# A change to a kernel

A Trainium2 kernel in Tile. Each change is traced through the code before it is run; then its result is given, and at the end why.

## The inputs

From the reference program:

~~~python
D_MODEL = 1024
BATCH = 1
SEQ = 2048
DEPTH = 1
SSM_WIDTH = D_MODEL // 2
SSM_GROUP = 16
SSM_GROUPS = SSM_WIDTH // SSM_GROUP
SSM_STATE = 64
ATTN_HEADS = 8
ATTN_HEAD_DIM = 64
ATTN_WIDTH = ATTN_HEADS * ATTN_HEAD_DIM
Q_BLOCK = 128
LN_EPS = 1e-5
DEEPNORM_ALPHA = (2.0 * DEPTH) ** 0.25
DEEPNORM_BETA = (8.0 * DEPTH) ** -0.25
IN_SPLITS = (SSM_WIDTH, SSM_WIDTH, ATTN_WIDTH, ATTN_WIDTH, ATTN_WIDTH, ATTN_HEADS,
             ATTN_WIDTH, D_MODEL, D_MODEL)
IN_COLS = sum(IN_SPLITS)
kernel_name = "hybrid_s5_fox_gated_deepnorm"
~~~

The reference program's inputs, by name, type and shape:

~~~text
x: float32 [1, 2048, 1024]
c: float32 [1, 1024]
w_ada: float32 [1, 1024, 3072]
b_ada: float32 [1, 3072]
w_in: float32 [1, 1024, 5128]
b_f: float32 [1, 8]
lam_re: float32 [1, 32, 64]
lam_im: float32 [1, 32, 64]
log_dt: float32 [1, 32]
ssm_b_re: float32 [1, 32, 64, 16]
ssm_b_im: float32 [1, 32, 64, 16]
ssm_c_re: float32 [1, 32, 16, 64]
ssm_c_im: float32 [1, 32, 16, 64]
ssm_d: float32 [1, 512]
w_glu: float32 [1, 512, 1024]
w_proj_ssm: float32 [1, 512, 1024]
w_proj_attn: float32 [1, 512, 1024]
w_out: float32 [1, 1024, 1024]
ln_g: float32 [1, 1024]
ln_b: float32 [1, 1024]
~~~

## The kernel

This version passes the check below. Parts that the changes do not touch are left out, as marked.

~~~python
from contextlib import ExitStack
import concourse.bass as bass
import concourse.tile as tile
from concourse import mybir
from concourse._compat import with_exitstack
from concourse.masks import make_identity
F32 = mybir.dt.float32
F32R = mybir.dt.float32r
I32 = mybir.dt.int32
AF = mybir.ActivationFunctionType
ALU = mybir.AluOpType
AX = mybir.AxisListType
PSUM = bass.MemoryType.PSUM
S = 2048
D = 1024
NW = 4
WT = 512
KD = D // 128
NG = 32
GH = 16
CL = 8
NCH = S // CL
CW = WT // CL
NH = 8
DH = 64
ALPHA = 2.0 ** 0.25
EPS = 1e-5
NEG = 1.0e30
PI_2 = 1.5707963267948966
PI_A = 1.5703125
PI_B = 4.837512969970703e-4
PI_C = 7.549790126404332e-8
PKN = 163
C_XS, C_ZS, C_Q, C_K, C_V, C_F, C_ZA, C_GS, C_GA = 0, 512, 1024, 1536, 2048, 2560, 2568, 3080, 4104
class Model:
    LAT = 70.0
    def __init__(self):
        self.t = dict(pe=0.0, dve=0.0, act=0.0, pool=0.0, sp=0.0, dma=0.0)
        self.wr, self.ac = {}, {}
        self.slots, self.count = {}, {}
        self.held = []
    def tile(self, pool, shape, dtype, tag=None, bufs=1, name=None):
        if tag is None:
            return pool.tile(shape, dtype, name=name)
        n = self.count.get((id(pool), tag), 0)
        self.count[id(pool), tag] = n + 1
        key = (id(pool), tag, n % bufs)
        old = self.slots.get(key)
        if old is not None:
            self.settle((), (old,))
        t = pool.tile(shape, dtype, tag=tag, bufs=bufs, name=name)
        self.slots[key] = t.tensor.name
        self.ac[t.tensor.name] = {"sp" if e == "in" else e: end for e, end in self.ac.get(old, {}).items()}
        return t
    @staticmethod
    def aps(kw):
        rd, wt = [], []
        for k, v in kw.items():
            if isinstance(v, bass.AP) and v.space != bass.MemoryType.DRAM:
                (wt if k in ("out", "accum_out") else rd).append(v.tensor.name)
        return rd, wt
# ... lines 62 to 101 left out
        by = n * o.shape[0] * 4
# ... lines 103 to 118 left out
    def settle(self, rd, wt):
        for h in [h for h in self.held if any(n in h[2] for n in rd) or any(n in h[1] or n in h[2] for n in wt)]:
            if h in self.held:
                self.release(h)
    def release(self, h):
        self.held.remove(h)
        h[3]()
    def flush(self, now):
        for h in [h for h in self.held if h[0] <= now]:
            self.release(h)
    def merge(self, streams):
        live = [[g, 0.0] for g in streams]
        def pump(e):
            try:
                e[1] = next(e[0])
            except StopIteration:
                live.remove(e)
# ... lines 136 to 152 left out
class Engine:
    def __init__(self, model, name, eng):
        self.m, self.name, self.eng = model, name, eng
    def __getattr__(self, op):
        fn = getattr(self.eng, op)
        def call(**kw):
            self.m.settle(*self.m.aps(kw))
            self.m.run(self.name, op, kw)
            return fn(**kw)
        return call
    def when(self, **kw):
        d = self.m.deps(self.name, kw)
        return d if self.name in ("pe", "sp") else max(d, self.m.t[self.name])
    def soon(self, op, **kw):
        yield self.when(**kw)
        getattr(self, op)(**kw)
    def later(self, op, **kw):
        rd, wt = self.m.aps(kw)
        self.m.settle(rd, wt)
        self.m.held.append((self.m.deps(self.name, kw), rd, wt, lambda: getattr(self, op)(**kw)))
@with_exitstack
def hybrid_layer(ctx: ExitStack, tc: tile.TileContext, x, c, w_ada, b_ada, w_in, b_f, lam_re, lam_im,
# ... lines 175 to 177 left out
    M = Model()
    T = M.tile
    pe, dve, act, pool, sp = (Engine(M, n, e) for n, e in (
        ("pe", nc.tensor), ("dve", nc.vector), ("act", nc.scalar), ("pool", nc.gpsimd), ("sp", nc.sync)))
    def scratch(name, shape):
        if scr is not None and name in scr:
            return scr[name]
        return nc.dram_tensor(name, shape, F32, kind="Internal").ap()
    x_sc = scratch("x_sc", (512, CL, NCH))
    y_sc = scratch("y_sc", (512, CL, NCH))
# ... lines 188 to 197 left out
    h_sc = scratch("h_sc", (512, S))
    ms_sc = scratch("ms_sc", (D, S))
    oz_sc = scratch("oz_sc", (512, S))
    def pl(es, name, bufs=1, **kw):
        return es.enter_context(tc.tile_pool(name=name, bufs=bufs, reuse_waits="tile", **kw))
    def pround(o, i):
        pool.tensor_scalar(out=o, in0=i, scalar1=1.0, scalar2=1.0, op0=ALU.mult, op1=ALU.mult)
    def f32(t):
        return t.bitcast(F32)
# ... lines 207 to 209 left out
    ident = const.tile([128, 128], F32, name="ident")
    maskb = const.tile([128, 128], F32, name="maskb")
    mods = const.tile([128, 24], F32, name="mods")
    cact = const.tile([128, KD], F32, name="cact")
    bt = const.tile([128, 24], F32, name="bt")
# ... lines 215 to 222 left out
    fz = stg.tile([128, 16, 8], F32, name="fz")
    bfb = stg.tile([128, 8], F32, name="bfb")
    utp = pl(esl, "ut01")
    uh = [[utp.tile([128, WT], F32R, name=f"uh{w}_{k}") for k in range(KD)] for w in range(2)]
    ul = [[utp.tile([128, WT], F32R, name=f"ul{w}_{k}") for k in range(KD)] for w in range(2)]
# ... lines 228 to 231 left out
    def ps_tile(n=[0]):
        n[0] += 1
        tag, bufs = (("acc", 1) if n[0] % 4 == 0 else ("sc", 3))
        return T(psp, [128, 512], F32, tag=tag, bufs=bufs, name="pp")
    def pt_tile():
        return T(psp, [128, 512], F32, tag="pt", bufs=2, name="pt")
    def bg_tile():
        return T(psp, [128, 512], F32, tag="bg", bufs=2, name="bg")
    def load_wide(col, n):
        raw = T(wpa, [128, KD, 264], F32, tag="raw", bufs=1, name="raw")
        sp.later("dma_start", out=raw[:, :, 0:n], in_=w_in2[:, col:col + n].rearrange("(k p) n -> p k n", p=128))
        return raw
    def split_wide(raw, n):
        hi = T(wpa, [128, KD, 264], F32R, tag="hi", bufs=2, name="hi")
        lo = T(wpa, [128, KD, 264], F32R, tag="lo", bufs=2, name="lo")
        for k0 in range(0, KD, 2):
            s = (slice(None), slice(k0, k0 + 2), slice(0, n))
            pround(hi[s], raw[s])
            pool.tensor_sub(out=lo[s], in0=raw[s], in1=f32(hi[s]))
        return hi, lo
# ... lines 252 to 265 left out
    done = dict(ln=[0] * NW, mods=False, tr=0, xl=4, lo=0)
    def until(f):
        return lambda: 0.0 if f() else None
    def modulation():
        cth = adp.tile([128, KD], F32, name="cth")
        acc = adp.tile([128, 2 * D], F32, name="acc")
# ... lines 272 to 287 left out
    def column_sums(acc, n, c0):
        for g in range(n // 512):
            ps = ps_tile()
            yield pe.when(out=ps, in_=acc)
            for i in range(4):
                pe.transpose(out=ps[:, i * 128:(i + 1) * 128], in_=acc[:, (4 * g + i) * 128:(4 * g + i + 1) * 128],
                             identity=ident)
            o = mods[:, c0 + 4 * g:c0 + 4 * g + 4]
            dve.tensor_reduce(out=o, in_=ps.rearrange("p (a b) -> p a b", b=128), axis=AX.X, op=ALU.add)
        e = c0 + n // 128
        dve.tensor_add(out=mods[:, c0:e], in0=mods[:, c0:e], in1=bt[:, c0:e])
    def load_ada(k):
        wt = T(adp, [128, 2 * D], F32, tag="wada", bufs=4, name="wada")
        sp.later("dma_start", out=wt, in_=w_ada[0][k * 128:(k + 1) * 128, 0:2 * D])
        wts.append(wt)
    wts, xq, lo_q = [], [], []
    def load_x(i):
        xt = T(lnp, [128, D], F32, tag="xt", bufs=5, name="xt")
        sp.later("dma_start", out=xt, in_=x2[i * 128:(i + 1) * 128, :])
        xq.append(xt)
# ... lines 308 to 330 left out
    def modulated():
        for u in range(8):
# ... lines 333 to 335 left out
            for k2 in range(0, KD, 2):
# ... lines 337 to 344 left out
                if u >= 4 and len(uh) < 4:
                    esad.close()
                    utq = pl(esl, "ut23")
                    for w_ in range(2, 4):
                        uh.append([utq.tile([128, WT], F32R, name=f"uh{w_}_{k}") for k in range(KD)])
                        ul.append([utq.tile([128, WT], F32R, name=f"ul{w_}_{k}") for k in range(KD)])
# ... lines 351 to 376 left out
        raw = load_wide(C_XS + 256, 256)
        yield sp.when(out=raw)
        ws.append(split_wide(raw, 256))
        wx = [(ws[0], 0), (ws[0], 128), (ws[1], 0), (ws[1], 128)]
        raw = load_wide(C_V, 256)
# ... lines 382 to 430 left out
    sp.dma_start(out=cact, in_=c[0].rearrange("(k p) -> p k", p=128))
# ... lines 432 to 434 left out
    sp.dma_start(out=bt, in_=b_ada[0].rearrange("(k p) -> p k", p=128))
    for k in range(4):
        load_ada(k)
    sp.dma_start(out=bfb, in_=b_f.to_broadcast([128, 8]))
# ... lines 439 to 441 left out
    def load_narrow(col):
        raw = T(wpb, [128, KD, 128], F32, tag="raw", bufs=2, name="raw")
        sp.later("dma_start", out=raw, in_=w_in2[:, col:col + 128].rearrange("(k p) n -> p k n", p=128))
        return raw
    def split_narrow(raw):
        hi = T(wpb, [128, KD, 128], F32R, tag="hi", bufs=2, name="hi")
        lo = T(wpb, [128, KD, 128], F32R, tag="lo", bufs=2, name="lo")
        for k0 in (0, 4):
            pround(hi[:, k0:k0 + 4], raw[:, k0:k0 + 4])
            pool.tensor_sub(out=lo[:, k0:k0 + 4], in0=raw[:, k0:k0 + 4], in1=f32(hi[:, k0:k0 + 4]))
        return hi, lo
    def projections():
        jobs = []
        for kind, col, n in (("k", C_K, 4), ("q", C_Q, 4), ("zs", C_ZS, 4), ("za", C_ZA, 4),
                             ("gs", C_GS, 8), ("ga", C_GA, 8)):
            for m in range(n):
                jobs.append((kind, m, col + 128 * m))
        raws = {2: load_narrow(jobs[2][2]), 3: load_narrow(jobs[3][2])}
        ws = {2: split_narrow(raws.pop(2))}
        for j, (kind, m, col) in enumerate(jobs):
# ... lines 462 to 467 left out
            for w in range(NW):
                ps = ps_tile()
                for kt in range(KD):
                    a, b = hi[:, kt, c0:c0 + 128], lo[:, kt, c0:c0 + 128]
                    yield pe.when(out=ps, a=a, b=b)
                    pe.matmul(out=ps, lhsT=a, rhs=uh[w][kt], start=(kt == 0), stop=False)
                    pe.matmul(out=ps, lhsT=a, rhs=ul[w][kt], start=False, stop=False)
                    pe.matmul(out=ps, lhsT=b, rhs=uh[w][kt], start=False, stop=(kt == KD - 1))
                if w == 0 and j + 1 in raws:
                    ws[j + 1] = split_narrow(raws.pop(j + 1))
                tk = slice(w * WT, (w + 1) * WT)
                if kind in "qk":
                    sc = 0.125 if kind == "q" else 1.0
                    dst = q_sc if kind == "q" else k_sc
                    st = T(stg, [128, 2, 512], F32, tag="st", bufs=2, name="st")
                    act.activation(out=st[:, 0].bitcast(F32R), in_=ps, func=AF.Copy, scale=sc)
                    dve.scalar_tensor_tensor(out=st[:, 1].bitcast(F32R), in0=ps, scalar=sc, in1=st[:, 0],
                                             op0=ALU.mult, op1=ALU.subtract)
                    sp.later("dma_start", out=dst[:, m * 128:(m + 1) * 128, tk].rearrange("a c t -> c a t"), in_=st)
                else:
                    st = T(stg, [128, 2, 512], F32, tag="st", bufs=2, name="st")
                    act.activation(out=st[:, 0], in_=ps, func=AF.Tanh, scale=0.5)
                    dst = {"za": za_sc, "zs": zs_sc, "gs": gs_sc, "ga": ga_sc}[kind]
                    if kind[0] == "z":
                        dve.scalar_tensor_tensor(out=st[:, 1], in0=st[:, 0], scalar=1.0, in1=ps, op0=ALU.add,
                                                 op1=ALU.mult)
                    sp.later("dma_start", out=dst[m * 128:(m + 1) * 128, tk], in_=st[:, int(kind[0] == "z")])
            if j == 1:
                M.flush(float("inf"))
# ... lines 497 to 499 left out
    def forget_bias():
        with ExitStack() as es:
# ... lines 502 to 504 left out
            ab, e, s, s2, r = (fp.tile([128, n], F32, name=f"f{i}") for i in range(5))
            yield from act.soon("activation", out=ab, in_=z, func=AF.Abs)
            yield from act.soon("activation", out=e, in_=ab, func=AF.Exp, scale=-1.0)
            yield from dve.soon("tensor_scalar", out=s, in0=e, scalar1=2.0, scalar2=None, op0=ALU.add)
            dve.reciprocal(out=s, in_=s)
# ... lines 510 to 519 left out
            one = fp.tile([8, 512], F32, name="fone")
            nc.vector.memset(one, 1.0)
            prev = None
            for w in range(NW):
# ... lines 524 to 527 left out
                row = fp.tile([8, 512], F32, name=f"frow{w}")
                kw = dict(out=row, data0=one, data1=ps[0:8, :], op0=ALU.mult, op1=ALU.add,
                          initial=0.0 if prev is None else prev[:, 511:512])
                yield from dve.soon("tensor_tensor_scan", **kw)
                sp.later("dma_start", out=f_sc[:, w * WT:(w + 1) * WT], in_=row)
                prev = row
            yield sp.when(in_=prev)
            M.flush(float("inf"))
    def gate():
        with ExitStack() as es:
            gp = pl(es, "gp", side="right")
            acc = gp.tile([128, D], F32, name="gacc")
            for k in range(KD):
                wt = T(gp, [128, D], F32, tag="wg", bufs=2, name="wg")
                yield sp.when(out=wt)
# ... lines 543 to 550 left out
            dve.tensor_scalar(out=mods[:, 16:24], in0=mods[:, 16:24], scalar1=1.0 / 16.0, scalar2=None, op0=ALU.mult)
            sp.later("dma_start", out=gt_sc[0].rearrange("(k p) -> p k", p=128), in_=mods[:, 16:24])
    def ssm_params():
        with ExitStack() as es:
            p0 = pl(es, "spp", side="right")
            pk = p0.tile([128, NG, PKN], F32, name="pk")
            uv = p0.tile([128, 4, NG], F32, name="uv")
# ... lines 558 to 560 left out
            def t32():
                n_t[0] += 1
                return p.tile([32, 64], F32, name=f"t32_{n_t[0]}")
            lr, li = t32(), t32()
            ldt = p.tile([32, 1], F32, name="ldt")
            sp.dma_start(out=lr, in_=lam_re[0])
            sp.dma_start(out=li, in_=lam_im[0])
            sp.dma_start(out=ldt, in_=log_dt[0].rearrange("(g o) -> g o", o=1))
            yield from act.soon("activation", out=ldt, in_=ldt, func=AF.Exp)
            mag, arg = t32(), t32()
            act.activation(out=mag, in_=lr, func=AF.Exp, scale=ldt)
            dve.tensor_scalar(out=arg, in0=li, scalar1=ldt, scalar2=None, op0=ALU.mult)
            def rnd(o, i, scale):
                dve.tensor_scalar(out=o, in0=i, scalar1=scale, scalar2=12582912.0, op0=ALU.mult, op1=ALU.add)
                dve.tensor_scalar(out=o, in0=o, scalar1=-12582912.0, scalar2=None, op0=ALU.add)
# ... lines 576 to 585 left out
            def horner(o, co):
                dve.tensor_scalar(out=o, in0=r2, scalar1=co[0], scalar2=co[1], op0=ALU.mult, op1=ALU.add)
                for k in co[2:]:
                    dve.tensor_mul(out=o, in0=o, in1=r2)
                    dve.tensor_scalar(out=o, in0=o, scalar1=k, scalar2=None, op0=ALU.add)
# ... lines 591 to 601 left out
            def lin(o, p0_, q0, p1, q1, sub):
                dve.tensor_mul(out=a, in0=p0_, in1=q0)
                dve.tensor_mul(out=b, in0=p1, in1=q1)
                (dve.tensor_sub if sub else dve.tensor_add)(out=o, in0=a, in1=b)
# ... lines 606 to 609 left out
            NP = 21
            Q = p.tile([32, NP, 128], F32, name="Qp")
# ... lines 612 to 635 left out
            def put(o, t, s_lo, s_hi):
                for hf, s in ((0, s_lo), (1, s_hi)):
                    dve.tensor_scalar(out=o[:, hf * 64:(hf + 1) * 64], in0=t, scalar1=s, scalar2=None, op0=ALU.mult)
# ... lines 639 to 647 left out
            Z = p.tile([32, 2, 128], F32, name="Zp")
            put(Z[:, 0, :], cr, 1.0, 1.0)
            put(Z[:, 1, :], ci, -1.0, 1.0)
            for i0 in range(0, NP + 2, 12):
# ... lines 652 to 654 left out
                for i in range(n):
                    src = Q[:, i0 + i, :] if i0 + i < NP else Z[:, i0 + i - NP, :]
                    pe.transpose(out=ps[:, i * 32:(i + 1) * 32], in_=src, identity=ident[0:32, 0:32])
                for i in range(n):
                    q = i0 + i
                    o = pk[:, :, 128 + q] if q < 19 else uv[:, q - 19, :]
                    src = ps[:, i * 32:(i + 1) * 32]
                    yield from act.soon("activation", out=o, in_=src, func=AF.Copy)
                    if q < 8 or 9 <= q < 17:
                        act.activation(out=pk[:, :, 154 - q if q < 8 else 171 - q], in_=src, func=AF.Copy)
            esq.close()
            with ExitStack() as es2:
                pb = pl(es2, "spb", side="right")
                bs = pb.tile([128, NG, GH], F32, name="bs")
                bw = pb.tile([128, NG, GH], F32, name="bw")
                t1 = pb.tile([128, NG, GH], F32, name="t1")
                yield sp.when(out=bs)
                for src, o1, o2 in ((ssm_b_re, bs[0:64], bw[64:128]), (ssm_b_im, bs[64:128], bw[0:64])):
                    for o in (o1, o2):
                        sp.dma_start(out=o, in_=src[0].rearrange("g p h -> p g h"))
                crb = uv[:, 2, :].unsqueeze(2).to_broadcast([128, NG, GH])
                cib = uv[:, 3, :].unsqueeze(2).to_broadcast([128, NG, GH])
# ... lines 677 to 681 left out
                for o, (a_, b_) in ((2, (ssm_c_re, ssm_c_im)), (3, (ssm_c_im, ssm_c_re))):
                    cn = T(pb, [128, 4, 128], F32, tag="cn", bufs=1, name="cn")
                    yield sp.when(out=cn)
                    for src, hf in ((a_, 0), (b_, 1)):
                        sp.dma_start(out=cn[:, :, hf * 64:(hf + 1) * 64],
                                     in_=src[0].rearrange("(t g) h p -> (g h) t p", t=4))
                    ps = pt_tile()
                    yield pe.when(out=ps, in_=cn)
                    for t in range(4):
                        pe.transpose(out=ps[:, t * 128:(t + 1) * 128], in_=cn[:, t, :], identity=ident)
                    act.activation(out=pk[:, :, o * 16:(o + 1) * 16],
                                   in_=ps.rearrange("p (g h) -> p g h", h=GH), func=AF.Copy)
            ta_ = [p0.tile([128, NG, 8], F32, name=f"ta{i}") for i in range(2)]
            u_ = [p0.tile([128, NG], F32, name=f"u{i}") for i in range(2)]
            for cc, ss in ((64, 80), (96, 112)):
# ... lines 697 to 699 left out
                n = 1
                while n < 16:
                    ub = uv[:, 0, :].unsqueeze(2).to_broadcast([128, NG, n])
                    vb = uv[:, 1, :].unsqueeze(2).to_broadcast([128, NG, n])
# ... lines 704 to 721 left out
    def side():
        yield until(lambda: done.get("wide"))
        yield from forget_bias()
        yield from gate()
        yield from ssm_params()
        p = sq["p"] = pl(esss, "ssp", side="right")
        sq["dsk"] = p.tile([16, NG], F32, name="dsk")
        sp.dma_start(out=sq["dsk"], in_=ssm_d[0].rearrange("(g h) -> h g", h=GH))
        sq["kp"] = p.tile([16, 2, 240], F32, name="kp")
        nc.gpsimd.memset(sq["kp"], 0.0)
        sq["sign"] = p.tile([128, 1], F32, name="sgn")
# ... lines 733 to 739 left out
    def stage_l():
        yield until(lambda: sq["ready"])
        p = sq["p"]
        for g in range(NG):
            yield until(lambda: sq["c"] >= g - 3 and sq["x"] >= g - 1)
            pk = T(p, [128, PKN], F32, tag="pk", bufs=4, name="pkg")
            xr = T(p, [128, NCH], F32, tag="xr", bufs=2, name="xr")
            yield sp.when(out=pk, b=xr)
            sp.dma_start(out=pk, in_=pk_sc[g])
            sp.dma_start(out=xr, in_=x_sc[g * GH:(g + 1) * GH].rearrange("h j c -> (h j) c"))
            sq["st"][g] = dict(pk=pk, xr=xr)
    def stage_a():
        yield until(lambda: sq["ready"])
        p, sign = sq["p"], sq["sign"]
        for g in range(NG):
            yield until(lambda: g in sq["st"] and sq["b"] >= g)
            d = sq["st"][g]
            pk = d["pk"]
            ar, ai = pk[:, 128:137], pk[:, 137:146]
            def bc(t, n):
                return t.unsqueeze(2).to_broadcast([128, n, GH])
            def bm(t, n):
                return t.unsqueeze(1).to_broadcast([128, n, GH])
            def gj(t):
                return t.unsqueeze(1).to_broadcast([128, GH, CL])
            def gh(t):
                return t.unsqueeze(2).to_broadcast([128, GH, CL])
            G = T(p, [128, GH, CL], F32, tag="G", bufs=1, name="G")
            t1 = T(p, [128, GH, CL], F32, tag="t1", bufs=1, name="t1")
            CA = T(p, [128, 9, GH], F32, tag="CA", bufs=1, name="CA")
            t2 = T(p, [128, 9, GH], F32, tag="t2", bufs=1, name="t2")
# ... lines 771 to 793 left out
    def stage_b():
        for g in range(NG):
            yield until(lambda: sq["a"] > g and sq["d"] >= g - 1)
            p, d = sq["p"], sq["st"][g]
            ps = bg_tile()
# ... lines 799 to 803 left out
            xl = T(p, [128, NCH], F32R, tag="xl", bufs=2, name="xl")
            yield from act.soon("activation", out=xh, in_=d["xr"], func=AF.Copy)
            so = d["CA"][:, 1:9, :].rearrange("p t h -> p h t")
            ohv, olv = (t.rearrange("p (h t) -> p h t", t=CL) for t in (oh, ol))
            yield pe.when(out=ps, a=d["pk"], b=d["CA"], c=d["G"])
            pe.matmul(out=ps[0:16, 0:128], lhsT=d["pk"][:, 0:16],
# ... lines 810 to 813 left out
            kd = T(p, [16, 128], F32, tag="kd", bufs=1, name="kd")
            act.activation(out=ih, in_=ps[:, 128:256], func=AF.Copy)
            act.activation(out=ohv, in_=so, func=AF.Copy)
            yield dve.when(in_=ps)
            dve.tensor_copy(out=kd, in_=ps[0:16, 0:128])
# ... lines 819 to 829 left out
            tx = T(p, [128, 2, 128], F32, tag="tx", bufs=1, name="tx")
            for j in range(CL):
                o = (CL - 1 - j) * 16
                sp.later("dma_start", out=tx[j:128:CL], in_=k_[:, :, o:o + 128])
            d["tx"] = tx
            sq["b"] = g + 1
            yield until(lambda: sq["t"] > g)
    def stage_t():
        for g in range(NG):
            yield until(lambda: g in sq["st"] and "tx" in sq["st"][g] and sq["d"] >= g - 1)
            p, d = sq["p"], sq["st"][g]
            TT = T(p, [128, 2, 128], F32R, tag="T", bufs=2, name="T")
            tx = d["tx"]
            yield from act.soon("activation", out=TT.rearrange("p a (h t) -> p a t h", h=GH),
                                in_=tx.rearrange("p a (t h) -> p a t h", h=GH), func=AF.Copy)
            d["t"] = (TT[:, 0, :], TT[:, 1, :])
            sq["t"] = g + 1
    def mm3(ps, a, b, start, stop):
        pe.matmul(out=ps, lhsT=a[0], rhs=b[0], start=start, stop=False)
        pe.matmul(out=ps, lhsT=a[0], rhs=b[1], start=False, stop=False)
        pe.matmul(out=ps, lhsT=a[1], rhs=b[0], start=False, stop=stop)
    def swap(o, i):
        yield act.when(out=o, in_=i)
        for a, b in ((0, 64), (64, 0)):
            act.activation(out=o[a:a + 64, :], in_=i[b:b + 64, :], func=AF.Copy)
    def stage_c():
        for g in range(NG):
            yield until(lambda: g in sq["st"] and "x" in sq["st"][g] and "tables" in sq["st"][g])
            p, d = sq["p"], sq["st"][g]
            ps = bg_tile()
            U = ps[:, 0:NCH]
# ... lines 861 to 875 left out
    def stage_r():
        for g in range(NG):
            yield until(lambda: g in sq["st"] and "g" in sq["st"][g])
            p, d = sq["p"], sq["st"][g]
            n = NCH - 1
# ... lines 881 to 891 left out
            sq["r"] = g + 1
            yield from act.soon("activation", out=sh[:, 1:NCH], in_=m1[:, 0:n], func=AF.Copy)
            yield from dve.soon("tensor_sub", out=sl[:, 1:NCH], in0=m1[:, 0:n], in1=f32(sh[:, 1:NCH]))
            d["s"] = (sh, sl)
    def stage_d():
        for g in range(NG):
            yield until(lambda: g in sq["st"] and "s" in sq["st"][g] and "t" in sq["st"][g])
            p, d = sq["p"], sq["st"][g]
            ps = bg_tile()
            Y = ps[:, 0:NCH]
# ... lines 902 to 907 left out
            y2 = T(p, [128, NCH], F32, tag="y2", bufs=2, name="y2")
            yield from act.soon("activation", out=q2, in_=Y, func=AF.Square, scale=0.044715 ** 0.5)
            yield from dve.soon("scalar_tensor_tensor", out=q2, in0=q2, scalar=1.0, in1=Y, op0=ALU.add, op1=ALU.mult)
            yield from act.soon("activation", out=q2, in_=q2, func=AF.Tanh, scale=0.7978845608028654)
            yield from dve.soon("scalar_tensor_tensor", out=y2, in0=q2, scalar=1.0, in1=Y, op0=ALU.add, op1=ALU.mult)
            sp.later("dma_start", out=y_sc[g * GH:(g + 1) * GH].rearrange("h t c -> (h t) c"), in_=y2)
            sq["e"] = g + 1
    at = dict(k={}, v={}, f={}, n=0, q={}, qr=0)
    rounds = [(h, p_) for h in range(NH) for p_ in range(8)]
    RING = 6
    def load_keys():
        h, j = divmod(at["n"], 4)
        at["n"] += 1
        ks = T(at["p"], [128, 512], F32R, tag="ks", bufs=RING, name="ks")
        vs = T(at["p"], [128, 4, 128], F32R, tag="vs", bufs=RING, name="vs")
        fb = T(at["p"], [128, 512], F32, tag="fb", bufs=RING, name="fb")
        tk = slice(j * 512, (j + 1) * 512)
        for a in range(2):
            sp.dma_start(out=f32(ks[a * 64:(a + 1) * 64]), in_=k_sc[a, h * 64:(h + 1) * 64, tk])
        sp.dma_start(out=fb, in_=f_sc[h:h + 1, tk].to_broadcast([128, 512]))
        sp.dma_start(out=f32(vs), in_=v_sc[h, tk, :].rearrange("(n p) e -> p n e", p=128))
        at["k"][h, j], at["v"][h, j], at["f"][h, j] = ks, vs, fb
    def load_q():
        r = at["qr"]
        at["qr"] += 1
        h, p_ = rounds[r]
        qd = T(at["p"], [128, 2, 256], F32R, tag="qd", bufs=3, name="qd")
        for hf in range(2):
            sp.dma_start(out=f32(qd[hf * 64:(hf + 1) * 64]),
                         in_=q_sc[:, h * 64:(h + 1) * 64, p_ * 256:(p_ + 1) * 256].rearrange("a d t -> d a t"))
        at["q"][r] = qd
    esat, esb = ExitStack(), ExitStack()
    def pools():
        nonlocal atp, bgp
        yield until(lambda: done.get("ssm"))
        if stop >= 2:
            at["p"] = pl(esat, "atin", side="right")
            load_keys()
            load_q()
            load_q()
            load_keys()
        yield until(lambda: done.get("proj"))
        M.flush(float("inf"))
        eswb.close()
        esl.close()
        if stop < 2:
            return
        bgp = pl(esb, "bgp")
        atp = pl(esat, "atp", side="right")
        done["at"] = done["bg"] = True
    atp = bgp = None
    NCK = 24
    WR = 10
    ck = dict(tiles={}, used=0, loaded=0)
    def weight_chunks():
        order = [(w_glu, 4 + i // 2 if i % 2 == 0 else i // 2) for i in range(8)]
        order += [(w_proj_ssm, i) for i in range(8)] + [(w_proj_attn, i) for i in range(8)]
        yield until(lambda: done.get("bg"))
        for n, (src, i) in enumerate(order):
            yield until(lambda: n < WR or n - WR in ck["free"])
            raw = T(bgp, [128, 4, 128], F32, tag="wraw", bufs=2, name="wraw")
            yield sp.when(out=raw)
            sp.dma_start(out=raw, in_=src[0][:, i * 128:(i + 1) * 128].rearrange("(k p) n -> p k n", p=128))
            hi = T(bgp, [128, 4, 128], F32R, tag="wh", bufs=WR, name="wh")
            lo = T(bgp, [128, 4, 128], F32R, tag="wl", bufs=WR, name="wl")
            yield from pool.soon("tensor_scalar", out=hi, in0=raw, scalar1=1.0, scalar2=1.0, op0=ALU.mult,
                                 op1=ALU.mult)
            yield from pool.soon("tensor_sub", out=lo, in0=raw, in1=f32(hi))
            ck["tiles"][n] = (hi, lo)
    ck["free"] = set()
    def mm4(ps, n, bh, bl, o=slice(None)):
        hi, lo = ck["tiles"][n]
        for kt in range(4):
            yield until(lambda: len(bl) > kt)
            yield pe.when(out=ps, a=hi, b=lo, c=bh[kt], d=bl[kt])
            pe.matmul(out=ps, lhsT=hi[:, kt, :], rhs=bh[kt][:, o], start=(kt == 0), stop=False)
            pe.matmul(out=ps, lhsT=hi[:, kt, :], rhs=bl[kt][:, o], start=False, stop=False)
            pe.matmul(out=ps, lhsT=lo[:, kt, :], rhs=bh[kt][:, o], start=False, stop=(kt == 3))
    act_in = {}
    def inputs():
        yield until(lambda: done.get("bg"))
        for kind in ("y", "h", "o") if stop > 2 else ("y", "h"):
            for w in range(NW):
                if kind == "h":
                    yield until(lambda: w < done.get("glu", 0))
                if kind == "o":
                    yield until(lambda: done.get("oz", 0) >= w + 1)
                hs, lq = [], []
                act_in[kind, w] = (hs, lq)
                tk = slice(w * WT, (w + 1) * WT)
                for kt in range(4):
                    rv = T(bgp, [128, WT], F32, tag="yr", bufs=2, name="yr")
                    r = slice(kt * 128, (kt + 1) * 128)
                    if kind == "y":
                        rv = rv.rearrange("p (t c) -> p t c", t=CL)
                        src = y_sc[r, :, w * CW:(w + 1) * CW]
                    else:
                        src = (h_sc if kind == "h" else oz_sc)[r, tk]
                    yield sp.when(out=rv)
                    sp.dma_start(out=rv, in_=src)
                    yield until(lambda: done.get("used", 0) >= len(act_in) - 2)
                    hi = T(bgp, [128, WT], F32R, tag="bh", bufs=8, name="bh")
                    lo = T(bgp, [128, WT], F32R, tag="bl", bufs=8, name="bl")
                    hv, lv = hi, lo
                    if kind == "y":
                        hv, lv = (t.rearrange("p (c t) -> p t c", t=CL) for t in (hi, lo))
                    yield from pool.soon("tensor_scalar", out=hv, in0=rv, scalar1=1.0, scalar2=1.0, op0=ALU.mult,
                                         op1=ALU.mult)
                    yield from pool.soon("tensor_sub", out=lv, in0=rv, in1=f32(hi).rearrange("p (c t) -> p t c", t=CL)
                                         if kind == "y" else f32(hi))
                    hs.append(hi)
                    lq.append(lo)
    sides, side_q = [], []
    def load_side():
        kind, w, m = sides.pop(0)
        zt = T(bgp, [128, 512], F32, tag="zt", bufs=3, name="zt")
        r = slice(m * 128, (m + 1) * 128)
        if kind == "o":
            tk = slice(w * 256, (w + 1) * 256)
            sp.later("dma_start", out=zt[:, 0:256], in_=ga_sc[r, tk])
            sp.later("dma_start", out=zt[:, 256:512], in_=ms_sc[r, tk])
        else:
            sp.later("dma_start", out=zt, in_=(zs_sc if kind == "y" else gs_sc)[r, w * WT:(w + 1) * WT])
        side_q.append(zt)
    def next_side():
        while sides and len(side_q) < 2:
            if sides[0][0] == "o" and (done.get("used", 0) < 8 or stop < 3):
                break
            load_side()
        return side_q.pop(0)
    def background():
        sides.extend([("y", w, m) for w in range(NW) for m in range(4)] +
                     [("h", w, m) for w in range(NW) for m in range(8)] +
                     [("o", u, m) for u in range(8) for m in range(8)])
        for w in range(NW):
            yield until(lambda: ("y", w) in act_in)
            bh, bl = act_in["y", w]
            tk = slice(w * WT, (w + 1) * WT)
            for m in range(4):
                zt = next_side()
                pb, pa = bg_tile(), bg_tile()
                yield until(lambda: 2 * m + 1 in ck["tiles"])
                yield from mm4(pb, 2 * m, bh, bl)
                yield from mm4(pa, 2 * m + 1, bh, bl)
                if w == NW - 1:
                    ck["free"] |= {2 * m, 2 * m + 1}
                th = T(bgp, [128, 512], F32, tag="th", bufs=2, name="th")
                act.activation(out=th, in_=pb, func=AF.Tanh, scale=0.25)
                yield dve.when(out=th)
                dve.scalar_tensor_tensor(out=th, in0=th, scalar=1.0, in1=pa, op0=ALU.add, op1=ALU.mult)
                yield from pool.soon("tensor_mul", out=th, in0=th, in1=zt)
                sp.later("dma_start", out=h_sc[m * 128:(m + 1) * 128, tk], in_=th)
            done["used"] = done.get("used", 0) + 1
            M.flush(float("inf"))
            done["glu"] = w + 1
        for w in range(NW):
            yield until(lambda: ("h", w) in act_in)
            bh, bl = act_in["h", w]
            tk = slice(w * WT, (w + 1) * WT)
            for m in range(8):
                zt = next_side()
                ps = bg_tile()
                yield until(lambda: 8 + m in ck["tiles"])
                yield from mm4(ps, 8 + m, bh, bl)
                if w == NW - 1:
                    ck["free"].add(8 + m)
                yield dve.when(out=zt, in_=zt)
                dve.scalar_tensor_tensor(out=zt, in0=zt, scalar=1.0, in1=ps, op0=ALU.add, op1=ALU.mult)
                sp.later("dma_start", out=ms_sc[m * 128:(m + 1) * 128, tk], in_=zt)
            done["used"] += 1
            if w == NW - 1:
                M.flush(float("inf"))
        if stop < 3:
            return
        yield until(lambda: "fin" in done)
        fin = done["fin"]
        for u in range(8):
            w, o = u // 2, slice((u % 2) * 256, (u % 2) * 256 + 256)
            yield until(lambda: ("o", w) in act_in)
            bh, bl = act_in["o", w]
            mg[u] = []
            for m in range(8):
                zt = next_side()
                gt, mt = zt[:, 0:256], zt[:, 256:512]
                ps = bg_tile()
                yield until(lambda: 16 + m in ck["tiles"] and 8 * u + m - MR < done.get("mused", 0))
                yield from mm4(ps[:, 0:256], 16 + m, bh, bl, o)
                mh = T(fin, [128, 256], F32R, tag="mh", bufs=MR, name="mh")
                ml = T(fin, [128, 256], F32R, tag="ml", bufs=MR, name="ml")
                yield dve.when(out=gt, in_=gt)
                dve.scalar_tensor_tensor(out=gt, in0=gt, scalar=1.0, in1=ps[:, 0:256], op0=ALU.add, op1=ALU.mult)
                dve.tensor_add(out=mt, in0=mt, in1=gt)
                yield from act.soon("activation", out=mh, in_=mt, func=AF.Copy)
                yield from dve.soon("tensor_sub", out=ml, in0=mt, in1=f32(mh))
                mg[u].append((mh, ml))
            if u % 2:
                done["used"] += 1
    MR = 12
    mg = {}
    box = {}
    exps = []
    def scores():
        fds = {}
        yield until(lambda: done.get("at"))
        def diag(r):
            h, p_ = rounds[r]
            fd = T(atp, [128, 2, 128], F32, tag="fd", bufs=3, name="fd")
            o = (p_ % 2) * 256
            pool.tensor_add(out=fd, in0=at["f"][h, p_ // 2][:, o:o + 256].rearrange("p (b k) -> p b k", b=2),
                            in1=maskb.unsqueeze(1).to_broadcast([128, 2, 128]))
            fds[r] = fd
        for r, (h, p_) in enumerate(rounds):
            yield until(lambda: done.get("tt", 0) >= r - 2)
            if at["qr"] < min(r + 3, len(rounds)):
                load_q()
            if at["n"] < 4 * NH and at["n"] <= 4 * h + p_ // 2 + 2 and (at["n"] - RING) // 4 < (done.get("tt", 0)) // 8:
                load_keys()
            yield until(lambda: (h, p_ // 2) in at["k"] or keys_wait(r))
            if r not in fds:
                diag(r)
            qd = at["q"].pop(r)
            srow = T(atp, [128, 2, S], F32, tag="srow", bufs=3, name="srow")
            mx = T(atp, [128, 2, 5], F32, tag="mx", bufs=3, name="mx")
# ... lines 1131 to 1136 left out
            for qb in range(2):
                i = 2 * p_ + qb
                slot = 0
                for b in range(nb):
# ... lines 1141 to 1148 left out
                    for c0, c1, bias in ((0, off, fb[:, 0:max(off, 1)]), (off, off + 128, fds[r][:, qb, :])):
                        if c1 > c0 and c1 <= 512:
                            dve.tensor_tensor_reduce(out=srow[:, qb, 512 * b + c0:512 * b + c1], in0=ps[:, c0:c1],
                                                     in1=bias, scale=1.0, scalar=-3.0e38, op0=ALU.subtract,
# ... lines 1153 to 1155 left out
                if qb == 0:
                    nc.gpsimd.memset(srow[:, 0, 128 * (i + 1):128 * (i + 2)], 0.0)
                exps.append((r, qb, i, srow, nm, ls, li, lb))
                if qb == 0 and r + 1 < len(rounds) and (rounds[r + 1][0], rounds[r + 1][1] // 2) in at["f"]:
                    diag(r + 1)
            done["qk"] = r + 1
    def keys_wait(r):
        if (at["n"] - RING) // 4 < done.get("tt", 0) // 8 or at["n"] < RING:
            load_keys()
        return rounds[r][0] * 4 + rounds[r][1] // 2 < at["n"]
    def exponentials():
        while True:
            yield lambda: 0.0 if exps or done.get("qk", 0) == len(rounds) else None
            if not exps:
                return
            r, qb, i, srow, nm, ls, li, lb = exps.pop(0)
            v = srow[:, qb, 0:128 * (i + 1)]
            yield from act.soon("activation", out=v, in_=v, func=AF.Exp, bias=nm[:, qb:qb + 1],
                                accum_out=ls[:, qb:qb + 1])
            if qb:
# ... lines 1176 to 1179 left out
    def weights_times_v():
        for r, (h, p_) in enumerate(rounds):
            yield until(lambda: r in box)
            srow, lb = box.pop(r)
            za = T(atp, [64, 256], F32, tag="za", bufs=2, name="za")
            sp.dma_start(out=za, in_=za_sc[h * 64:(h + 1) * 64, p_ * 256:(p_ + 1) * 256])
            nt = p_ + 1
            pend, t, acc, first = [], 0, None, True
            pt = None
            while t < nt or pend:
                rt = rp = None
                if t < nt and len(pend) < 3:
                    if pt is None:
                        pt = pt_tile().rearrange("p (a b) -> p a b", a=2)
                    rt = pe.when(out=pt, in_=srow)
                if pend:
                    if acc is None:
                        acc = T(psp, [128, 512], F32, tag="acc", bufs=1, name="acc")
                    rp = pe.when(out=acc, a=pend[0][1], b=pend[0][2], c=lb)
                r_ = min(v for v in (rt, rp) if v is not None)
                yield r_
                if rp is None or (rt is not None and rt <= rp):
                    for kt in range(2):
                        for qb in range(2):
                            o = (2 * t + kt) * 128
                            pe.transpose(out=pt[:, kt, qb * 128:(qb + 1) * 128], in_=srow[:, qb, o:o + 128],
                                         identity=ident)
                    ph = T(atp, [128, 2, 256], F32R, tag="ph", bufs=3, name="ph")
                    plo = T(atp, [128, 2, 256], F32R, tag="pl", bufs=3, name="pl")
                    act.activation(out=ph, in_=pt, func=AF.Copy)
                    dve.tensor_sub(out=plo, in0=pt, in1=f32(ph))
                    pend.append((t, ph, plo))
                    t += 1
                    pt = None
                    if t == nt:
                        done["tr"] = r + 1
                else:
                    t_, ph, plo = pend.pop(0)
                    if first:
                        for qb in range(2):
                            pe.transpose(out=acc[0:64, 256 + qb * 128:256 + (qb + 1) * 128], in_=lb[:, qb, :],
                                         identity=ident)
                        first = False
                    for kt in range(2):
                        v = at["v"][h, t_ // 2][:, 2 * (t_ % 2) + kt, :]
                        pe.matmul(out=acc[:, 0:256], lhsT=v, rhs=ph[:, kt, :], start=(t_ == 0 and kt == 0), stop=False)
                        pe.matmul(out=acc[:, 0:256], lhsT=v, rhs=plo[:, kt, :], start=False,
                                  stop=(t_ == nt - 1 and kt == 1))
            done["tt"] = r + 1
            tmp = T(atp, [64, 256], F32, tag="ot", bufs=2, name="ot")
            o = T(atp, [64, 256], F32, tag="oo", bufs=2, name="oo")
            act.activation(out=tmp, in_=acc[64:128, 0:256], func=AF.Copy)
            yield dve.when(in_=tmp)
            dve.tensor_add(out=tmp, in0=acc[0:64, 0:256], in1=tmp)
            dve.tensor_mul(out=o, in0=tmp, in1=acc[0:64, 256:512])
            pool.tensor_mul(out=o, in0=o, in1=za)
            sp.later("dma_start", out=oz_sc[h * 64:(h + 1) * 64, p_ * 256:(p_ + 1) * 256], in_=o)
        M.flush(float("inf"))
        esat.close()
        done["oz"] = NW
    def output():
        yield until(lambda: done.get("oz", 0) == NW)
        fin = pl(ctx_r, "fin")
        done["fin"] = fin
        wo = [[fin.tile([128, KD, 512], F32R, name=f"wo{a}{i}") for i in range(2)] for a in "hl"]
        rows = [fin.tile([128, D], F32, name=n) for n in ("gtb", "lgb", "lbb")]
        for i in range(2):
            for k in range(KD):
                raw = T(fin, [128, 512], F32, tag="wor", bufs=2, name="wor")
                yield sp.when(out=raw)
                sp.dma_start(out=raw, in_=w_out[0][k * 128:(k + 1) * 128, i * 512:(i + 1) * 512])
                yield from act.soon("activation", out=wo[0][i][:, k], in_=raw, func=AF.Copy)
                yield from dve.soon("tensor_sub", out=wo[1][i][:, k], in0=raw, in1=f32(wo[0][i][:, k]))
        for t, src in zip(rows, (gt_sc, ln_g, ln_b)):
            sp.dma_start(out=t, in_=src.to_broadcast([128, D]))
        gtb, lgb, lbb = rows
        done["rows"] = lgb, lbb
        for u in range(8):
            for i in range(2):
                t0 = u * 256 + i * 128
                xt = T(fin, [128, D], F32, tag="xt", bufs=1, name="xt3")
                rt = T(fin, [128, D], F32, tag="rt", bufs=2, name="rt3")
                sp.later("dma_start", out=xt, in_=x2[t0:t0 + 128, :])
                o = slice(i * 128, (i + 1) * 128)
                for hf in range(2):
                    cs = slice(hf * 512, (hf + 1) * 512)
                    ps = T(psp, [128, 512], F32, tag="sc", bufs=3, name="po")
                    for kt in range(KD):
                        yield until(lambda: u in mg and len(mg[u]) > kt)
                        mh, ml = mg[u][kt]
                        yield pe.when(out=ps, a=mh, b=ml, c=wo[0][hf], d=wo[1][hf])
                        pe.matmul(out=ps, lhsT=mh[:, o], rhs=wo[0][hf][:, kt, :], start=(kt == 0), stop=False)
                        pe.matmul(out=ps, lhsT=mh[:, o], rhs=wo[1][hf][:, kt, :], start=False, stop=False)
                        pe.matmul(out=ps, lhsT=ml[:, o], rhs=wo[0][hf][:, kt, :], start=False, stop=(kt == KD - 1))
                        if i and hf:
                            done["mused"] = done.get("mused", 0) + 1
                    dve.tensor_mul(out=rt[:, cs], in0=ps, in1=gtb[:, cs])
                    dve.scalar_tensor_tensor(out=rt[:, cs], in0=xt[:, cs], scalar=ALPHA, in1=rt[:, cs],
                                             op0=ALU.mult, op1=ALU.add)
                tails.append((t0, rt))
    tails = []
    ctx_r = ExitStack()
    def tail():
        for n in range(16):
            yield until(lambda: tails)
            t0, rt = tails.pop(0)
            fin = done["fin"]
            st = T(fin, [128, 2, 6], F32, tag="st3", bufs=2, name="st3")
            mv = T(fin, [128, 1, 2], F32, tag="mv3", bufs=2, name="mv3")
            for hf in range(2):
                yield from dve.soon("bn_stats", out=st[:, hf, :], in_=rt[:, hf * 512:(hf + 1) * 512])
            dve.bn_aggr(out=mv[:, 0, :], in_=st)
            rs, nm = yield from rstd_of(fin, mv, 1)
            lgb, lbb = done["rows"]
            for hf in range(2):
                c = slice(hf * 512, (hf + 1) * 512)
                yield from dve.soon("scalar_tensor_tensor", out=rt[:, c], in0=rt[:, c], scalar=mv[:, 0, 0:1],
                                    in1=lgb[:, c], op0=ALU.subtract, op1=ALU.mult)
                yield from dve.soon("scalar_tensor_tensor", out=rt[:, c], in0=rt[:, c], scalar=rs, in1=lbb[:, c],
                                    op0=ALU.mult, op1=ALU.add)
                sp.later("dma_start", out=out[0, t0:t0 + 128, c], in_=rt[:, c])
    streams = [side(), stage_d(), stage_r(), stage_c(), stage_t(), stage_b(), stage_a(), stage_l(), pools()]
    if stop >= 2:
# ... lines 1303 to 1312 left out
_INS = ['x', 'c', 'w_ada', 'b_ada', 'w_in', 'b_f', 'lam_re', 'lam_im', 'log_dt', 'ssm_b_re', 'ssm_b_im',
        'ssm_c_re', 'ssm_c_im', 'ssm_d', 'w_glu', 'w_proj_ssm', 'w_proj_attn', 'w_out', 'ln_g', 'ln_b']
_OUTS = [((1, S, D), 'float32')]
def kernel(**inputs):
# ... lines 1317 to 1323 left out
    for name in _INS:
        a = _np.ascontiguousarray(inputs[name])
        arrays[f"in_{name}_dram"] = a
        args.append(nc.dram_tensor(f"in_{name}_dram", a.shape, _mybir.dt.from_np(a.dtype), kind="ExternalInput").ap())
    for i, (shape, dtype) in enumerate(_OUTS):
        dt = _mybir.dt.from_np(_np.dtype(dtype))
        args.append(nc.dram_tensor(f"out_{i}_dram", shape, dt, kind="ExternalOutput").ap())
# ... lines 1331 to 1335 left out
~~~

## The check

Each version is built for the chip and then run in the instruction-level simulator with its race detector on. The run must end, and the outputs must be finite and agree with the reference within bounds. A version can fail by a data race, a semaphore race, a deadlock, NaN or inf, wrong values, a read of memory that it has not written, or a refusal by the build. The simulator fills memory that was never written with NaN and refuses most reads of bytes that still belong to an earlier tile. Tile gives a tile its slot at its first write; tiles of one tag take their slots in the order in which the code first writes them, while other ready work may be reordered; a deadlock over slots is found when the kernel is built. The race detector takes semaphore waits and drains, with what follows from them, as order. Queue order serves between TensorE's matmuls and transposes, except in the row-tile case below; on another engine it does not order a compute instruction's write after an earlier compute instruction's read, whatever the distance. It also counts as data races, when nothing orders them, two engines on one PSUM bank and 32-partition quadrant, reads included; two matmuls from different row tiles of one tiling mode into one bank and quadrant; and two Pool instructions in which different Q7 cores both read or both write the same 16 partitions, the cores being counted from each operand's start partition. A wait on an engine's compute instruction covers its earlier compute instructions. Most reads of SBUF or PSUM bytes last written under another tensor's name are refused, padding included.

## Change 1, to the kernel above

~~~diff
--- before.py
+++ after.py
@@ -963,11 +963,18 @@
         order = [(w_glu, 4 + i // 2 if i % 2 == 0 else i // 2) for i in range(8)]
         order += [(w_proj_ssm, i) for i in range(8)] + [(w_proj_attn, i) for i in range(8)]
         yield until(lambda: done.get("bg"))
-        for n, (src, i) in enumerate(order):
+        raws = []
+        def load():
+            if order:
+                src, i = order.pop(0)
+                raw = T(bgp, [128, 4, 128], F32, tag="wraw", bufs=2, name="wraw")
+                sp.later("dma_start", out=raw, in_=src[0][:, i * 128:(i + 1) * 128].rearrange("(k p) n -> p k n", p=128))
+                raws.append(raw)
+        load()
+        for n in range(NCK):
             yield until(lambda: n < WR or n - WR in ck["free"])
-            raw = T(bgp, [128, 4, 128], F32, tag="wraw", bufs=2, name="wraw")
-            yield sp.when(out=raw)
-            sp.dma_start(out=raw, in_=src[0][:, i * 128:(i + 1) * 128].rearrange("(k p) n -> p k n", p=128))
+            load()
+            raw = raws.pop(0)
             hi = T(bgp, [128, 4, 128], F32R, tag="wh", bufs=WR, name="wh")
             lo = T(bgp, [128, 4, 128], F32R, tag="wl", bufs=WR, name="wl")
             yield from pool.soon("tensor_scalar", out=hi, in0=raw, scalar1=1.0, scalar2=1.0, op0=ALU.mult,
@@ -986,37 +993,49 @@
     act_in = {}
     def inputs():
         yield until(lambda: done.get("bg"))
-        for kind in ("y", "h", "o") if stop > 2 else ("y", "h"):
-            for w in range(NW):
-                if kind == "h":
-                    yield until(lambda: w < done.get("glu", 0))
-                if kind == "o":
-                    yield until(lambda: done.get("oz", 0) >= w + 1)
-                hs, lq = [], []
-                act_in[kind, w] = (hs, lq)
-                tk = slice(w * WT, (w + 1) * WT)
-                for kt in range(4):
-                    rv = T(bgp, [128, WT], F32, tag="yr", bufs=2, name="yr")
-                    r = slice(kt * 128, (kt + 1) * 128)
-                    if kind == "y":
-                        rv = rv.rearrange("p (t c) -> p t c", t=CL)
-                        src = y_sc[r, :, w * CW:(w + 1) * CW]
-                    else:
-                        src = (h_sc if kind == "h" else oz_sc)[r, tk]
-                    yield sp.when(out=rv)
-                    sp.dma_start(out=rv, in_=src)
-                    yield until(lambda: done.get("used", 0) >= len(act_in) - 2)
-                    hi = T(bgp, [128, WT], F32R, tag="bh", bufs=8, name="bh")
-                    lo = T(bgp, [128, WT], F32R, tag="bl", bufs=8, name="bl")
-                    hv, lv = hi, lo
-                    if kind == "y":
-                        hv, lv = (t.rearrange("p (c t) -> p t c", t=CL) for t in (hi, lo))
-                    yield from pool.soon("tensor_scalar", out=hv, in0=rv, scalar1=1.0, scalar2=1.0, op0=ALU.mult,
-                                         op1=ALU.mult)
-                    yield from pool.soon("tensor_sub", out=lv, in0=rv, in1=f32(hi).rearrange("p (c t) -> p t c", t=CL)
-                                         if kind == "y" else f32(hi))
-                    hs.append(hi)
-                    lq.append(lo)
+        order = [(kind, w, kt) for kind in (("y", "h", "o") if stop > 2 else ("y", "h")) for w in range(NW)
+                 for kt in range(4)]
+        raws = []
+        def load():
+            kind, w, kt = order.pop(0)
+            rv = T(bgp, [128, WT], F32, tag="yr", bufs=2, name="yr")
+            r = slice(kt * 128, (kt + 1) * 128)
+            if kind == "y":
+                rv = rv.rearrange("p (t c) -> p t c", t=CL)
+                src = y_sc[r, :, w * CW:(w + 1) * CW]
+            else:
+                src = (h_sc if kind == "h" else oz_sc)[r, w * WT:(w + 1) * WT]
+            sp.later("dma_start", out=rv, in_=src)
+            raws.append((kind, w, kt, rv))
+        def there():
+            kind, w, kt = order[0]
+            return kind == "y" or (kind == "h" and w < done.get("glu", 0)) or (kind == "o" and done.get("oz", 0) == NW)
+        while order or raws:
+            while order and len(raws) < 2 and there():
+                load()
+            if not raws:
+                yield until(there)
+                continue
+            kind, w, kt, rv = raws.pop(0)
+            if order and there():
+                load()
+            if kt == 0:
+                act_in[kind, w] = ([], [])
+            hs, lq = act_in[kind, w]
+            yield until(lambda: done.get("used", 0) >= len(act_in) - 2)
+            hi = T(bgp, [128, WT], F32R, tag="bh", bufs=8, name="bh")
+            lo = T(bgp, [128, WT], F32R, tag="bl", bufs=8, name="bl")
+            hv, lv, fv = hi, lo, f32(hi)
+            if kind == "y":
+                hv, lv, fv = (t.rearrange("p (c t) -> p t c", t=CL) for t in (hi, lo, f32(hi)))
+            if kind == "y" and w == 0:
+                yield from act.soon("activation", out=hv, in_=rv, func=AF.Copy)
+            else:
+                yield from pool.soon("tensor_scalar", out=hv, in0=rv, scalar1=1.0, scalar2=1.0, op0=ALU.mult,
+                                     op1=ALU.mult)
+            yield from pool.soon("tensor_sub", out=lv, in0=rv, in1=fv)
+            hs.append(hi)
+            lq.append(lo)
     sides, side_q = [], []
     def load_side():
         kind, w, m = sides.pop(0)
@@ -1243,11 +1262,18 @@
         done["fin"] = fin
         wo = [[fin.tile([128, KD, 512], F32R, name=f"wo{a}{i}") for i in range(2)] for a in "hl"]
         rows = [fin.tile([128, D], F32, name=n) for n in ("gtb", "lgb", "lbb")]
+        raws = []
+        def load(n):
+            raw = T(fin, [128, 512], F32, tag="wor", bufs=2, name="wor")
+            sp.later("dma_start", out=raw, in_=w_out[0][(n % KD) * 128:(n % KD + 1) * 128,
+                                                       (n // KD) * 512:(n // KD + 1) * 512])
+            raws.append(raw)
+        load(0)
         for i in range(2):
             for k in range(KD):
-                raw = T(fin, [128, 512], F32, tag="wor", bufs=2, name="wor")
-                yield sp.when(out=raw)
-                sp.dma_start(out=raw, in_=w_out[0][k * 128:(k + 1) * 128, i * 512:(i + 1) * 512])
+                if i * KD + k + 1 < 2 * KD:
+                    load(i * KD + k + 1)
+                raw = raws.pop(0)
                 yield from act.soon("activation", out=wo[0][i][:, k], in_=raw, func=AF.Copy)
                 yield from dve.soon("tensor_sub", out=wo[1][i][:, k], in0=raw, in1=f32(wo[0][i][:, k]))
         for t, src in zip(rows, (gt_sc, ln_g, ln_b)):
~~~

### Trace

1. Diff, in order.
 - `weight_chunks`: the `wraw` DMA (2 slots) becomes `sp.later` in `load()`, one chunk ahead; the loop becomes `range(NCK)`.
 - `inputs`: the `yr` DMA (2 slots) becomes `sp.later` in `load()`; `there()` replaces the `glu`/`oz` waits; `act_in` is filled when `kt == 0` is popped; the first rounding of `("y", 0)` moves from Pool to ScalarE; `fv` names the f32 view.
 - `output`: the `wor` DMA (2 slots) becomes `sp.later`, one ahead, with indices from `n`.
 - No shape, tag or buffer count changes, so no space sum is due.

2. Can a deferred DMA be issued after its reader? `Engine.call` runs `self.m.settle(*self.m.aps(kw))` before `fn(**kw)`, and `settle` releases any held entry whose written names include a name being read. `pool.tensor_scalar(in0=raw)` and `act.activation(in_=rv)` pass through that call, so each load precedes its first read in code order. Tile then supplies the semaphore. A rearranged `rv` keeps its tensor name.

3. `weight_chunks` by hand. Before the loop raw0 is held. At n=0 raw1 is made, raw0 popped and read twice. At n=1 `load()` makes raw2 in the model's slot 0; raw0's reads are already in the code. At n=10 `n - WR in ck["free"]` is tested before the load, as before. At n=23 `order` is empty, so nothing loads, and `raws` holds raw23. `NCK = 24` equals 8+8+8. At most two tiles are live.

4. `output` by hand. `load(0)`; trip 0 loads 1 and pops 0. For n=8 the rows are `0:128` and the columns `512:1024`, matching i=1, k=0. For n=15 the rows are `896:1024`. The last trip has 16 < 16 false and does not load. Two live, two slots.

5. `inputs` by hand. The inner `while` loads yr0 and yr1, both held. yr0 is popped, leaving one, and `if order and there(): load()` makes yr2 while yr0 is still unread. `T` finds old = yr0 and runs `settle((), (old,))`, which issues yr0's DMA. Three tiles are then outstanding over two slots, and the same holds on each steady trip.

6. Does yr2 overwrite yr0 before Pool or ScalarE has read it? A flush can issue yr2's DMA while the generator waits at `used` or in `soon`, so the write may stand in the code ahead of yr0's reads. The slot, however, is given at the first write, and a tile's release depends on all its accessors. yr2's DMA must therefore wait for yr0's reads even though they come later in code. No bytes are overwritten early.

7. Can that wait close a cycle? With yr0 and yr1 written, yr2 waits for yr0's two reads. Those need yr0's DMA (already issued by `settle`) and a `bh`/`bl` slot, which needs matmuls on older tiles, which need weights and older activations. None of these needs yr2.
 If the flush issues yr2 before yr1, the slots hold yr0 and yr2, and yr1 takes yr0's slot after its reads. On the next trip, making yr3 settles yr1, so yr1 is written before yr3. At that point yr0's reads are in the code, and yr3 waits only on yr1 or yr2, whose reads come in turn.
 The dependency graph is acyclic, but it needs other SP and Pool work to be placed ahead of the blocked DMA. For `("y", 2)` that includes the `zt` loads and the matmuls that raise `used`. Other ready work may be reordered, so this closes on that rule. It remains the weak place: the passing loops gate reuse so that the old reads stand first.

8. DRAM order. `y_sc` reads start after `done["bg"]`, which `pools` sets after `M.flush(float("inf"))`. `h_sc` block w is loaded only when `w < done["glu"]`, and `background` runs the flush before `done["glu"] = w + 1`. `oz_sc` is read only with `oz == NW`, set after the flush in `weights_times_v`. Deferral only moves these reads later. No printed line writes those regions again.

9. Do the generator's gates stop the build? At y3's last block, `order[0]` is `("h", 0, 0)`; if `glu` is 0, nothing loads, the remaining tiles drain, and `yield until(there)` waits while `order` is not empty. `act_in` gains its entry after the same `glu`/`oz` condition as before, and the test `used >= len(act_in) - 2` sees the same counts: y2 needs 1, h0 needs 3, o3 needs 10. `background` raises `used` to 4, 8 and up without needing a later block. At the end both lists are empty and the loop ends.

10. Does `flush` trip over a nested release? It walks a snapshot and calls `self.held.remove(h)`. A released `yr`, `wraw` or `wor` load settles only its own tile's name, and each such tile has one load, so none is removed twice.

11. The ScalarE operand. `act.activation(out=hv, in_=rv, func=AF.Copy)` reads SBUF `[128, 8, 64]` and writes an F32R view with step 8, both 3-D with partitions in dim 0. `stage_b` already rounds into F32R with Copy. The Trainium skill's ScalarE page gives SBUF operands and a plain copy on that engine. `fv` has the same `p t c` order as `rv` and `lv`, so `hi + lo` rebuilds the value. Pool's `tensor_sub` now reads another engine's write, which Tile orders by semaphore. `hs`/`lq` are appended after both, and `mm4` waits on `len(bl) > kt`.

12. Not decidable from print: `deps`, `run` and most of `merge` are left out. Deferred tiles already pass through `soon` in `background` (`zt`).

13. Weighing. No race, unwritten read or value change was found. The riskiest access is yr2's DMA traced before yr0's reads with two slots; it closes because the slot comes at the first write and no dependency runs back from those reads to yr2. The forecast is a pass, with a slot deadlock at build as the main rival.

Verdict before the run: it passes the check (chance of passing: 66 in 100).

### Result

The version deadlocked.

~~~text
DeadlockException: Deadlock detected!
Tile yr_10090 (needed by I-10091, InstDMACopy from kernel.py::161) is waiting for a slot of tag 'yr' (without tag= or offset=, a tile's tag is its name) of pool 'bgp' (bufs=2); all of that tag's slots are held by yr_9745, yr_9980.
If the tiles on a line above must be live at the same time, raise bufs= for their tag or give some of them another tag.
  line 1357, in kernel: with _tile.TileContext(nc) as tc:
~~~

## Trying a fix

The message says that yr_10090, first written by the copy I-10091, finds both `yr` slots of `bgp` held by yr_9745 and yr_9980. Step 5 counted this: in `inputs` the inner `while` leaves two loads in `raws`, `raws.pop(0)` leaves one, and `if order and there():` then makes a third before the popped tile is read. Step 7 wrongly cleared it. The third copy can be traced during the wait on `used`, ahead of the popped tile's reads, for which a slot still waits; likely those reads depend on work placed behind it. That added `load()` sets the fault off. A repair must trace both reads of one tile before the next-but-one load. The inner `while` already does so. `weight_chunks` and `output` keep two tiles live, so neither has this slip.

~~~diff
--- before.py
+++ after.py
@@ -1018,6 +1018,4 @@
                 continue
             kind, w, kt, rv = raws.pop(0)
-            if order and there():
-                load()
             if kt == 0:
                 act_in[kind, w] = ([], [])
~~~

After a pop only one tile stays in `raws`; both reads of the popped tile are traced before the inner `while` loads again. At most two `yr` tiles are live over two slots, and every slot wait points to reads already in the code. Buffer counts and space do not change, and one load still stands ahead. The remaining risk is an ordering fault elsewhere in the new loads or in the ScalarE rounding, which the deadlock hid. Chance of passing: 88 in 100.

The patched version passed the check.

The run confirms that without the extra `load()` the check passes, though the patched version was not run on a chip; it does not show the dependency behind "likely", which is a guess. The patch cures the fault for the check and gives up only the third outstanding `yr` load. "A repair must trace both reads" is too strong: the message also offers "raise bufs=", untried here. No other printed loop needs mending.

## Why change 1 failed

What decides is the limit of two slots, likely together with the work that stands behind the blocked DMA on SP. The limit stands in the `bufs=2` of the `yr` tile, and a slot is freed only after all its tile's accessors, here the load and the two reads. Before the change, `inputs` made one tile at a time and wrote both of its reads before the next tile, so a load waited only for reads already in the code. The message does not print the rest of the cycle.

On a chip. The build stops while the instructions are being ordered, so no program exists and nothing reaches a chip.

The trace in hindsight. Step 5 found the fault: "Three tiles are then outstanding over two slots". Step 7 wrongly closed it with "None of these needs yr2" and "The dependency graph is acyclic". It traced data dependencies and trusted that other ready work would be placed ahead of the blocked DMA. It named the `zt` loads and the matmuls that raise `used`, yet did not test what follows if the `zt` loads stand behind that DMA on SP.

The printed code shows the danger. In `Model.tile` the new tile's `self.ac` is copied from the old tile's recorded accesses, and yr0's reads are not yet among them. `deps` is not printed, but if it goes by that record, the time that `later` stores does not wait for those reads. In any case `background` calls `M.flush(float("inf"))` after it raises `used` for a `y` block, which releases a DMA still held then. Step 13 ranked this place as riskiest but let the slot rule, which prevents an overwrite, stand as proof against a deadlock.

To carry over. When a load is moved ahead in a tile-slot ring, count the popped tile whose reads are not yet written as live: if that count exceeds `bufs`, the newest tile's DMA can be written ahead of those reads, at once if it is issued directly and during a wait if it is deferred, and can then block on its slot.
